# A change to a kernel

A Trainium2 kernel in raw Bass. Each change is traced through the code before it is run; then its result is given, and at the end why.

## The inputs

From the reference program:

~~~python
D_MODEL = 1024
BATCH = 1
SEQ = 256
DEPTH = 2
GRID_W = 64
CTX_LEN = 256
N_MOD = 6
NORM_EPS = 1e-6
NEG_INF = -1e30
ROPE_BASE = 10000.0
Q_BLOCK = 128
A_HEAD_DIM = 64
A_HEADS = D_MODEL // (2 * A_HEAD_DIM)
A_WIDTH = A_HEADS * A_HEAD_DIM
WIN_ROWS_MAX = 8
WIN_COLS = 16
B_WIDTH = D_MODEL // 2
B_CONV = 31
C_WIDTH = D_MODEL // 2
C_CONV = 3
D_QK_DIM = 64
D_V_DIM = 2 * D_QK_DIM
D_HEADS = D_MODEL // (4 * D_QK_DIM)
D_QK_COLS = D_HEADS * 2 * D_QK_DIM
D_WIDTH = D_HEADS * D_V_DIM
EVEN_IN = 3 * A_WIDTH + 2 * B_WIDTH
EVEN_OUT = A_WIDTH + B_WIDTH
ODD_IN = 3 * C_WIDTH + 2 * D_QK_COLS + D_WIDTH
ODD_OUT = C_WIDTH + D_WIDTH
N_GROUPS = 4
EXPERTS_PER_GROUP = 8
N_EXPERTS = N_GROUPS * EXPERTS_PER_GROUP
TOP_K = 2
D_EXPERT = D_MODEL // 4
N_EVEN = (DEPTH + 1) // 2
N_ODD = DEPTH // 2
kernel_name = "hybrid_natten_conformer_shortconv_diffattn_hmoe_dit"
_drawn_inputs = setup_inputs
def setup_inputs(seed: int = 0) -> dict:
    key = jax.random.key(seed)
    ks = iter(jax.random.split(key, 32))
    def nrm(shape, scale):
        return jax.random.normal(next(ks), shape, jnp.float32) * scale
    return {
        "x": nrm((BATCH, SEQ, D_MODEL), 1.0),
        "c": nrm((BATCH, D_MODEL), 1.0),
        "ctx": nrm((BATCH, CTX_LEN, D_MODEL), 1.0),
        "c_ctx": nrm((D_MODEL,), 1.0),
        "w_mod": nrm((DEPTH, D_MODEL, N_MOD * D_MODEL), D_MODEL ** -0.5),
        "b_mod": nrm((DEPTH, N_MOD * D_MODEL), 0.02),
        "norm_mix": 1.0 + nrm((DEPTH, D_MODEL), 0.05),
        "norm_ffn": 1.0 + nrm((DEPTH, D_MODEL), 0.05),
        "norm_final": 1.0 + nrm((D_MODEL,), 0.05),
        "even_w_in": nrm((N_EVEN, D_MODEL, EVEN_IN), D_MODEL ** -0.5),
        "even_w_out": nrm((N_EVEN, EVEN_OUT, D_MODEL), EVEN_OUT ** -0.5),
        "even_rpb": nrm((N_EVEN, A_HEADS, 2 * WIN_ROWS_MAX - 1, 2 * WIN_COLS - 1), 0.02),
        "even_dw": nrm((N_EVEN, B_CONV, B_WIDTH), B_CONV ** -0.5),
        "even_dw_b": nrm((N_EVEN, B_WIDTH), 0.01),
        "even_ln_g": 1.0 + nrm((N_EVEN, B_WIDTH), 0.05),
        "even_ln_b": nrm((N_EVEN, B_WIDTH), 0.01),
        "odd_w_in": nrm((N_ODD, D_MODEL, ODD_IN), D_MODEL ** -0.5),
        "odd_w_out": nrm((N_ODD, ODD_OUT, D_MODEL), ODD_OUT ** -0.5),
        "odd_conv": nrm((N_ODD, C_CONV, C_WIDTH), C_CONV ** -0.5),
        "odd_lambda": nrm((N_ODD, 4, D_QK_DIM), 0.1),
        "odd_subln": 1.0 + nrm((N_ODD, D_V_DIM), 0.05),
        "moe_wg": nrm((DEPTH, D_MODEL, N_GROUPS), D_MODEL ** -0.5),
        "moe_bg": nrm((DEPTH, N_GROUPS), 0.01),
        "moe_we": nrm((DEPTH, D_MODEL, N_EXPERTS), D_MODEL ** -0.5),
        "moe_be": nrm((DEPTH, N_EXPERTS), 0.01),
        "moe_w1": nrm((DEPTH, N_EXPERTS, D_MODEL, D_EXPERT), D_MODEL ** -0.5),
        "moe_w3": nrm((DEPTH, N_EXPERTS, D_MODEL, D_EXPERT), D_MODEL ** -0.5),
        "moe_w2": nrm((DEPTH, N_EXPERTS, D_EXPERT, D_MODEL), D_EXPERT ** -0.5),
    }
def setup_inputs(seed=0):
    import zlib
    import numpy as np
    out = dict(_drawn_inputs(seed))
    spreads = {}
    factors = {'even_rpb': 3.094, 'odd_subln': 2.754}
    for name, (base, spread) in spreads.items():
        noise = np.random.default_rng([zlib.crc32(name.encode()), seed]).standard_normal(out[name].shape)
        drawn = base * np.exp(spread * noise) if base else spread * noise
        out[name] = jnp.asarray(drawn.astype(out[name].dtype))
    for name, factor in factors.items():
        out[name] = (out[name] * factor).astype(out[name].dtype)
    return out
~~~

## The kernel

This version passes the check below. Parts that the changes do not touch are left out, as marked.

~~~python
from contextlib import ExitStack
import numpy as np
import concourse.bass as bass
from concourse import mybir
F32 = mybir.dt.float32
I32 = mybir.dt.int32
F16 = mybir.dt.float16
ALU = mybir.AluOpType
ACT = mybir.ActivationFunctionType
AX = mybir.AxisListType
P = 128
D = 1024
SEQ = 256
# ... lines 14 to 19 left out
NEG = -1e30
# ... lines 21 to 23 left out
PAD = TAPS // 2
# ... lines 25 to 28 left out
EXPERTS = GROUPS * PER_GROUP
BLK = 256
RING = 12
SLOT = NCH * BLK
PER_LOOP = 4
CAP = 64
NBLK = TOK // CAP
SKIP = 2048
MOD_PER_LAYER = 6
BANKS = 8
C_ID, C_SWAP, C_TRI, C_ONE, C_REV, C_IOTA, C_VAL, C_POW, C_OFF = 0, 128, 256, 384, 512, 640, 704, 720, 752
# ... lines 40 to 42 left out
def constants():
# ... lines 44 to 65 left out
    axis, half, f = (i % 64) // 32, (i % 32) // 16, i % 16
# ... lines 67 to 82 left out
def psum_plan():
# ... lines 84 to 88 left out
        for (t, h), bank in LATE_BANKS.items():
# ... lines 90 to 204 left out
    for n, (name, who, wide) in enumerate(jobs):
        if placed[name] is None:
            at += at % wide
            banks = [(at + k) % BANKS for k in range(wide)]
            at += wide
        else:
            banks = [placed[name]]
        drained[who] += 1
        plan[name] = dict(n=n, bank=banks[0], wide=wide, full=n + 1, who=who, drained=drained[who],
# ... lines 214 to 229 left out
    return at
SPARE = {0: {(1, 2): 3, (2, 2): 0, (4, 2): 4, (5, 2): 1, (7, 2): 2, (8, 2): 5},
         1: {(1, 2): 6, (3, 2): 4, (4, 2): 0, (6, 2): 1, (7, 2): 3, (9, 2): 2, (11, 0): 5}}
# ... lines 233 to 239 stand in the diff
    for e in range(EXPERTS):
        yield from ((e, 0), (e, 1))
        if e:
            yield e - 1, 2
    yield EXPERTS - 1, 2
IN_RING = {l: [w for w in order_of_use() if w not in SPARE[l]] for l in (0, 1)}
# ... lines 246 to 250 left out
def trunk(nc, A):
# ... lines 252 to 254 left out
    with ctx:
        def sb(name, shape, dt=F32):
            return ctx.enter_context(nc.sbuf_tensor(name, shape, dt))
        def sem(name):
            return ctx.enter_context(nc.semaphore(name))
        X = sb("X", [P, 4, D])
        ring = sb("ring", [P, RING, SLOT])
        RH = sb("RH", [P, 4096])
        RT = sb("RT", [P, 4096])
        RAB = sb("RAB", [P, 4096])
        G = sb("G", [P, 2, D])
        mod_rows = sb("mod_rows", [P, MOD_PER_LAYER + 2, BLK])
        modrow, grow = mod_rows[:, 0:MOD_PER_LAYER, :], mod_rows[:, MOD_PER_LAYER:, :]
        const = sb("const", [P, C_END])
        csilu = sb("csilu", [P, NCH, 32])
        zero_one = sb("zero_one", [P, 2, P], F16)
        craw = sb("craw", [P, 2, NCH])
        WR = sb("WR", [P, NCH, 64])
        RB = sb("RB", [P, GROUPS + EXPERTS])
        RM = sb("RM", [P, 2288])
        BIASF = sb("BIAS", [P, SLOT])
# ... lines 276 to 282 stand in the diff
        ps = ctx.enter_context(nc.psum_tensor("ps", [P, BANKS, 512], F32))
        ident = const[:, C_ID:C_ID + P]
        swap = const[:, C_SWAP:C_SWAP + P]
        reverse = const[:, C_REV:C_REV + P]
        ones = const[:, C_ONE:C_ONE + P]
        iota = const[:, C_IOTA:C_IOTA + CAP]
# ... lines 289 to 298 left out
        PROBS = [PR[:, :, :], G[:, 0, :].rearrange("p (h k) -> p h k", h=2), G[:, 1, :].rearrange("p (h k) -> p h k", h=2)]
# ... lines 300 to 304 left out
        Y = RAB[:, 2048:4096].rearrange("p (c t) -> p c t", c=4)
        DP = RAB[:, 2048:4096].rearrange("p (n k) -> p n k", n=4)
        Z = RM[:, :].rearrange("p (c s t) -> p c s t", c=4, s=2)
# ... lines 308 to 312 left out
        BIAS = BIASF[:, 0:1536].rearrange("p (h j k) -> p h j k", h=4, j=6)
        LAMROW, LAM_JUNK = BIASF[:, 1536:1792], BIASF[:, 1792:1920].rearrange("p (i n) -> p i n", i=2)
        COS, SIN = BIASF[:, 0:SEQ], BIASF[:, SEQ:2 * SEQ]
        GY = PR[:, 0, :]
# ... lines 317 to 321 left out
        back = [RAB[:, 0:2048], RAB[:, 2048:4096], RH[:, 2048:4096], RM[:, 0:2048]]
        XG = RH[:, 0:2048].rearrange("p (b d) -> p b d", b=4)
        YS = RH[:, 2048:3072].rearrange("p (b d) -> p b d", b=2)
        XGX, YSX = RH[:, 3072:3584], RH[:, 3584:4096]
        XT = RT[:, 0:1024].rearrange("p (b j a s) -> p b j a s", b=2, j=4, a=2)
        XTX = RT[:, 1024:1536].rearrange("p (j a s) -> p j a s", j=4, a=2)
        SA = RT[0:CAP, 1536:2048].rearrange("p (b f) -> p b f", b=2)
        HID = RT[0:CAP, 2048:2560].rearrange("p (b f) -> p b f", b=2)
# ... lines 330 to 338 stand in the diff
        sumsq = small[:, 0:20].rearrange("p (k t) -> p k t", k=5)
        root = small[:, 20:40].rearrange("p (k t) -> p k t", k=5)
# ... lines 341 to 348 stand in the diff
        rsum = small[:, 112:116]
        lam = small[:, 116:124]
        subln = small[:, 124:125]
        sublns = small[:, 125:126]
        dss = small[:, 128:136]
        droot = small[:, 136:144]
        drstd = small[:, 144:152]
        topw = small[:, 152:160].rearrange("p (t k) -> p t k", t=4)
# ... lines 357 to 369 left out
        choices, ranked = temp(272, 2, 4, EXPERTS), temp(528, 2, 4, EXPERTS)
# ... lines 371 to 421 left out
        gidx_ready, sidx_ready = sem("gidx_ready"), sem("sidx_ready")
        gathered = [sem(f"gathered{i}") for i in range(4)]
        scattered = [sem(f"scattered{i}") for i in range(2)]
# ... lines 425 to 427 left out
        y_full, y_ready = sem("y_full"), sem("y_ready")
        x_gidx, x_gathered, x_scattered = sem("x_gidx"), sem("x_gathered"), sem("x_scattered")
        x_xT_full, x_xT_ready = sem("x_xT_full"), sem("x_xT_ready")
        x_up_full, x_gate_ready, x_hid_ready = sem("x_up_full"), sem("x_gate_ready"), sem("x_hid_ready")
        x_hidT_full, x_hidT_ready = sem("x_hidT_full"), sem("x_hidT_ready")
        x_y_full, x_y_ready = sem("x_y_full"), sem("x_y_ready")
        late_zeroed = sem("late_zeroed")
        late_hot_ready, late_full, late_ready = sem("late_hot_ready"), sem("late_full"), sem("late_ready")
        most_stored, pairs_stored = sem("most_stored"), sem("pairs_stored")
        y_back = [[sem(f"y_back{t}{h}") for h in (0, 1)] for t in range(4)]
        y_scaled = sem("y_scaled")
        stored = sem("stored")
        lam_sums, lam_exp, lam_ready = sem("lam_sums"), sem("lam_exp"), sem("lam_ready")
# ... lines 441 to 448 left out
        tokens = [P * tiles_of[l] for l in (0, 1)]
        hrow = [nc.dram_tensor(f"hrow{l}", [2 * tokens[l], 512], F32).ap() for l in (0, 1)]
        gate_row = {(l, v): nc.dram_tensor(f"gate_row{l}{v}", [2, D], F32).ap() for l in (0, 1) for v in (2, 5)}
        pair_out = [nc.dram_tensor(f"pair_out{l}", [4 * tokens[l], 512], F32).ap() for l in (0, 1)]
# ... lines 453 to 478 left out
        def load_result_gate(eng):
            for half in (0, 1):
                eng.dma_start(GY[CAP * half:CAP * (half + 1), :],
                              gate_row[1, 5][0:1, 512 * half:512 * (half + 1)].broadcast_to([CAP, 512])).then_inc(ld_gate[1, 5], 16)
        def load_gate(eng, l, v):
            streams = (LATENT, CONTEXT)[:2 - l]
            eng.wait_ge(gate_stored[l, v], 16 * len(streams))
            for s in streams:
                eng.dma_start(G[:, s, :], gate_row[l, v][s:s + 1, :].broadcast_to([P, D])).then_inc(ld_gate[l, v], 16)
# ... lines 488 to 507 left out
        def router_weights(eng, l):
# ... lines 509 to 514 left out
            eng.dma_start(RB[:, 0:GROUPS], A["moe_bg"][l:l + 1, :].broadcast_to([P, GROUPS])).then_inc(ld_router[l], 16)
            eng.dma_start(RB[:, GROUPS:], A["moe_be"][l:l + 1, :].broadcast_to([P, EXPERTS])).then_inc(ld_router[l], 16)
        def gate_loaded(eng, l, v):
            eng.wait_ge(ld_gate[l, v], 16 * (2 - l))
        def chained(eng, semaphore):
            count = [0]
            def step(ins, wait=True):
                count[0] += 1
                ins.then_inc(semaphore, 1)
# ... lines 524 to 529 left out
        def _(sp):
# ... lines 531 to 557 left out
            def experts(l):
                base = at[f"moe{l}"]
                assert slots_filled[0] == base
                def weight(slot, landing, i, q, k):
                    e = i * PER_LOOP + q
                    one = slice(e, e + 1) if isinstance(e, int) else bass.ds(e, 1)
# ... lines 564 to 581 left out
                ahead = iter(IN_RING[l])
# ... lines 583 to 705 left out
        def _(pe):
            order = iter(plan)
            used = [0]
# ... lines 709 to 713 left out
            def close(mm):
                mm.then_inc(psum_full, 1)
# ... lines 716 to 718 left out
            def freed(mm):
                if free_due[0]:
                    mm.then_inc(ring_free, free_due[0])
                    free_due[0] = 0
# ... lines 723 to 874 left out
            def experts(l):
                n0, base = EXPERTS * l, at[f"moe{l}"]
# ... lines 877 to 879 left out
                def T(i, q, start=False):
                    n, b = i * PER_LOOP + (n0 + q), q % 2
                    pe.wait_ge(gathered[q % 4], (i + ((n0 + q) // 4 + 1)) * 16)
# ... lines 883 to 899 left out
                def U(i, q, start=False):
# ... lines 901 to 905 left out
                    up(w, lambda c: XT[:, b, c % 4, c // 4, :], ps[:, 2 + b, :]).then_inc(up_full, 1)
# ... lines 907 to 922 left out
                def Dn(i, q):
                    n, b = i * PER_LOOP + (n0 + q), q % 2
                    pe.wait_ge(hidT_ready, n + 1)
                    w = weight(i, q, 2)
                    down(w, lambda f: HT[:, q % 4, f, :], ps[:, 5 + b, :]).then_inc(y_full, 1)
# ... lines 928 to 935 left out
                def more(i, q, count):
                    w = [weight(i, q, k, wait=False) for k in (0, 1)]
                    bank = ps[:, 7, :]
                    with pe.If(count > 0):
                        with pe.Fori(0, count):
                            pe.wait_ge(x_y_ready, pe.snap(extras))
                            pe.reg_add(extras, extras, 1)
                            x = pe.snap(extras)
                            pe.wait_ge(x_gathered, x * 16)
                            for j in range(4):
                                mm = pe.transpose(bank[:, P * j:P * (j + 1)], XGX[:, j:512:4], ident)
                            mm.then_inc(x_xT_full, 1)
                            pe.wait_ge(x_xT_ready, x)
                            up(w, lambda c: XTX[:, c % 4, c // 4, :], bank).then_inc(x_up_full, 1)
                            pe.wait_ge(x_hid_ready, x)
                            pe.sem_inc(pe_passed, 1)
                            for f in (0, 1):
                                mm = pe.transpose(bank[:, CAP * f:CAP * (f + 1)], HIDX[:, f:BLK:2],
                                                  ident[0:CAP, 0:CAP])
                            mm.then_inc(x_hidT_full, 1)
                            pe.wait_ge(x_hidT_ready, x)
                            down(weight(i, q, 2), lambda f: HTX[:, f, :], bank).then_inc(x_y_full, 1)
                def used(i, q, ks):
                    free(sum(not isinstance(i, int) or (PER_LOOP * i + q, k) not in SPARE[l] for k in ks))
                def step(i, q, count, ahead=True):
                    if ahead:
                        T(*job_after(i, q, 1))
# ... lines 963 to 998 stand in the diff
                U(0, 0, start=(l == 0))
                emptied(1)
                T(0, 1, start=(l == 0))
# ... lines 1002 to 1005 left out
                more(0, 0, c[0])
                used(0, 0, (0, 1))
# ... lines 1008 to 1013 left out
                with pe.Fori(PEELED, LAST_GROUP) as i:
                    c = extra_counts(pe, l, i)
                    for q in range(PER_LOOP):
# ... lines 1017 to 1028 stand in the diff
            pe.wait_ge(ld_const, 16)
            for t in NORM_ORDER[0]:
                transpose_tile(0, t)
# ... lines 1032 to 1163 left out
            banks = {(t, h): open_bank("out", 0, t, h) for t in (3, 2) for h in (0, 1)}
# ... lines 1165 to 1188 left out
            def stream_T(s):
                banks = [open_bank("xT", s, i) for i in range(4)]
# ... lines 1191 to 1275 left out
            banks = {(t, h): bank_of(("out", 1, t, h)) for t in (1, 0) for h in (0, 1)}
# ... lines 1277 to 1308 left out
        def _(act):
            step = chained(act, act_step)
            def drain(out, bank, func=ACT.Copy, **kw):
# ... lines 1312 to 1318 left out
            for s in (LATENT, CONTEXT):
                act.dma_start(modrow[s:P:32, :, :],
                              A["b_mod"][0].rearrange("(v j n) -> j v n", j=4, n=BLK)).then_inc(ld_bmod, 16)
                for k, name in enumerate(("norm_mix", "norm_ffn")):
                    act.dma_start(grow[s:P:32, k, :], A[name][0].rearrange("(j n) -> j n", n=BLK)).then_inc(ld_bmod, 16)
# ... lines 1324 to 1328 left out
            def first_norm_tile(t):
                act.wait_ge(ld_x if t < 2 else ld_ctx, 16)
                step(act.activation(H[:, t, :], X[:, t, :], ACT.Square, accum_out=sumsq[:, 0, t:t + 1]))
                act.activation(root[:, 0, t:t + 1], sumsq[:, 0, t:t + 1], ACT.Sqrt,
                               scale=1.0 / D, bias=eps).then_inc(norm_root, 1)
            def squares_of(l, t, h, after=False):
# ... lines 1335 to 1343 left out
                else:
                    act.activation(root[:, k, t:t + 1], part[:, 1:2], ACT.Sqrt,
                                   scale=1.0 / D, bias=part[:, 2:3]).then_inc(norm_root, 1)
            def combine_pair(l, first):
                units = [(t, h) for t in TILE_ORDER[tiles_of[l]][first:first + 2] for h in (0, 1)]
                if first:
                    for t, h in units:
                        y = back[t][:, D * h:D * h + 512]
                        act.wait_ge(y_back[t][h], 16)
                        act.activation(y, y, ACT.Identity, scale=topw[:, t, 0:1]).then_inc(y_scaled, 1)
                for t, h in units:
                    squares_of(l, t, h, after=True)
            def stream_T(s):
                for i in (1, 3):
                    bank = full(act, "xT", s, i)
                    for r in (0, 1):
                        ins = act.activation(hT[:, 2 * i + r, SEQ * s:SEQ * (s + 1)], bank[:, SEQ * r:SEQ * (r + 1)], ACT.Identity,
                                             scale=cols[:, 2, 1, r, i, s:s + 1], bias=cols[:, 2, 0, r, i, s:s + 1])
                    ins.then_inc(act_drained, 1)
# ... lines 1363 to 1368 left out
            def modulated(l, t):
# ... lines 1370 to 1373 left out
                for j in range(4):
                    c = 4 + j
                    ins = act.activation(hT[:, c, P * t:P * (t + 1)], bank[:, P * j:P * (j + 1)], ACT.Identity,
                                         scale=cols[:, k, 1, c % 2, c // 2, s:s + 1], bias=cols[:, k, 0, c % 2, c // 2, s:s + 1])
                ins.then_inc(act_drained, 1)
# ... lines 1379 to 1403 left out
            def experts(l):
                n0 = EXPERTS * l
                def copy_xT(i, q):
                    n, b = i * PER_LOOP + (n0 + q), q % 2
                    act.wait_ge(xT_full, n + 1)
                    act.activation(XT[:, b, :, :, :].rearrange("p j a s -> p (j a s)"), ps[:, b, :],
                                   ACT.Copy).then_inc(xT_ready, 1)
                def silu(i, q):
                    n, b = i * PER_LOOP + (n0 + q), q % 2
                    act.wait_ge(up_full, n + 1)
                    act.activation(SA[:, b, :], ps[0:CAP, 2 + b, 0:BLK], ACT.Silu).then_inc(gate_ready, 1)
                def copy_y(i, q):
                    n, b = i * PER_LOOP + (n0 + q), q % 2
# ... lines 1417 to 1427 stand in the diff
                        with act.Fori(0, count):
                            act.reg_add(extras, extras, 1)
                            x = act.snap(extras)
                            act.wait_ge(x_xT_full, x)
                            act.activation(XTX.rearrange("p j a s -> p (j a s)"), bank, ACT.Copy).then_inc(x_xT_ready, 1)
                            act.wait_ge(x_up_full, x)
                            act.activation(SAX, bank[0:CAP, 0:BLK], ACT.Silu).then_inc(x_gate_ready, 1)
                            if l == 0:
                                act.wait_ge(x_y_full, x)
                                act.activation(YSX, bank, ACT.Copy).then_inc(x_y_ready, 1)
                def one(i, q, count, ahead=True):
                    if ahead:
                        copy_xT(*job_after(i, q, 1))
                    silu(i, q)
                    more(q, count)
                    if l == 0:
                        copy_y(i, q - 1)
                copy_xT(0, 0)
                silu(0, 0)
                copy_xT(0, 1)
                act.wait_ge(extra_ready, l + 1)
                c = extra_counts(act, l, 0)
                more(0, c[0])
                for q in range(1, PER_LOOP):
                    one(0, q, c[q])
                with act.Fori(1, LAST_GROUP) as i:
                    c = extra_counts(act, l, i)
                    for q in range(PER_LOOP):
# ... lines 1456 to 1466 stand in the diff
                first_norm_tile(t)
            act.wait_ge(ld_c, 64)
            act.activation(csilu[:, :, 0:2], craw[:, :, :].rearrange("p s c -> p c s"), ACT.Silu).then_inc(c_silu, 1)
# ... lines 1470 to 1489 left out
            for f in (0, 1):
                bank = full(act, "u", 0, f)
                for s in (LATENT, CONTEXT):
                    ins = act.activation(Z[:, f, s, PAD:PAD + SEQ], bank[:, SEQ * s:SEQ * (s + 1)], ACT.Identity,
                                         bias=first_shift[:, 2 * f + s:2 * f + s + 1])
                ins.then_inc(act_drained, 1)
            def exps(n):
# ... lines 1497 to 1499 left out
                for hh in (0, 1):
                    ins = act.activation(PROBS[n % 3][:, hh, keys], bank[:, hh, keys], ACT.Exp, bias=nmax[:, 2 * n + hh:2 * n + hh + 1],
                                         accum_out=sums[:, 2 * (n % 4) + hh:2 * (n % 4) + hh + 1])
                ins.then_inc(act_drained, 1)
# ... lines 1504 to 1580 left out
            def diff_exps(n):
                act.wait_ge(max_ready, UNITS + n + 1)
                for m in (0, 1):
                    drain(DP[:, 2 * (n % 2) + m, :], ps[:, plan["DS", n, m]["bank"], :], ACT.Exp,
# ... lines 1585 to 1633 left out
        def _(dve):
# ... lines 1635 to 1642 left out
            def modulation(l, v):
# ... lines 1644 to 1649 left out
                if v in (1, 4):
                    drained(dve, "mod", l, v)
                    dve.scalar_tensor_tensor(out=modrow[:, v, :], in0=modrow[:, v, :], scalar=1.0,
                                             in1=grow[:, v // 4, :], op0=ALU.add, op1=ALU.mult).then_inc(row_scale, 1)
# ... lines 1654 to 1669 left out
            def modulated(l, t):
# ... lines 1671 to 1674 left out
                for c in range(4):
                    ins = dve.tensor_scalar(hT[:, c, P * t:P * (t + 1)], bank[:, P * c:P * (c + 1)],
# ... lines 1677 to 1739 left out
            def route(l):
# ... lines 1741 to 1746 left out
                for k in (0, 1):
                    step(dve.tensor_tensor(rows_of[:, k * T:(k + 1) * T, :, :],
                                           choices[:, k, 0:T, :].unsqueeze(2).broadcast_to([P, T, 2, EXPERTS]),
                                           const[:, C_VAL + 8 * k:C_VAL + 8 * k + 2 * T].rearrange("p (t v) -> p t v", v=2)
                                           .unsqueeze(3).broadcast_to([P, T, 2, EXPERTS]), ALU.mult), wait=False)
                bank = full(dve, "rank", l)
                step(dve.tensor_tensor(ranked[:, :, 0:T, :], choices[:, :, 0:T, :],
                                       bank[:, 0:EXPERTS * T].rearrange("p (t e) -> p t e", t=T).unsqueeze(1)
                                       .broadcast_to([P, 2, T, EXPERTS]), ALU.mult), wait=False)
# ... lines 1756 to 1760 left out
                def hot(j):
# ... lines 1762 to 1764 left out
                    dve.scalar_tensor_tensor(
# ... lines 1766 to 1768 left out
                        op1=ALU.is_equal).then_inc(slot_hot, 1)
# ... lines 1770 to 1786 left out
                step(dve.tensor_scalar(idx[:, 1:n_blocks, 0, :], later[:, :, 0, :], const[:, C_OFF:C_OFF + 1], None, ALU.add), wait=False)
                step(dve.tensor_scalar(idx[:, 0, 1, :], bank[:, 0:EXPERTS], const[:, C_OFF + 1:C_OFF + 2], None, ALU.add), wait=False)
                done(dve.tensor_scalar(idx[:, 1:n_blocks, 1, :], later[:, :, 1, :], const[:, C_OFF + 1:C_OFF + 2], None, ALU.add))
# ... lines 1790 to 1793 left out
                step(dve.tensor_reduce(gsum[:, 0:T], rexp[:, 0:T, :], AX.X, ALU.add))
                step(dve.scalar_tensor_tensor(out=gsum[:, 0:T], in0=rexp[:, 4, 0:T], scalar=1.0, in1=gsum[:, 0:T],
                                              op0=ALU.add, op1=ALU.mult))
# ... lines 1797 to 1803 stand in the diff
                                       .rearrange("p (k t) -> p k t", k=2)[:, :, 0:2].unsqueeze(3).broadcast_to(of_token), ALU.mult))
                dve.tensor_tensor(late_of, late_by_choice[:, :, 0, :, :], late_by_choice[:, :, 1, :, :], ALU.add).then_inc(routed, 1)
            extras = dve.alloc_register("dve_extras")
            dve.reg_mov(extras, 0)
            def experts(l):
                n0 = EXPERTS * l
                def hidden(i, q):
                    n, b = i * PER_LOOP + (n0 + q), q % 2
                    dve.wait_ge(gate_ready, n + 1)
                    dve.tensor_tensor(HID[:, b, :], SA[:, b, :], ps[CAP:P, 2 + b, 0:BLK], ALU.mult).then_inc(hid_ready, 1)
                def copy_hT(i, q):
                    n, b = i * PER_LOOP + (n0 + q), q % 2
                    dve.wait_ge(hidT_full, n + 1)
                    dve.tensor_copy(HT[:, q % 4, :, ::-1], ps[:, 4, P * b:P * (b + 1)]
                                    .rearrange("p (f s) -> p f s", f=2)).then_inc(hidT_ready, 1)
                def more(q, count):
                    bank = ps[:, 7, :]
                    with dve.If(count > 0):
                        with dve.Fori(0, count):
                            dve.reg_add(extras, extras, 1)
                            x = dve.snap(extras)
                            dve.wait_ge(x_gate_ready, x)
                            dve.tensor_tensor(HIDX, SAX, bank[CAP:P, 0:BLK], ALU.mult).then_inc(x_hid_ready, 1)
                            dve.wait_ge(x_hidT_full, x)
                            dve.tensor_copy(HTX.rearrange("p f s -> p (f s)"), bank[:, 0:P]).then_inc(x_hidT_ready, 1)
                            if l == 1:
                                dve.wait_ge(x_y_full, x)
                                dve.tensor_tensor(YSX, bank, GY, ALU.mult).then_inc(x_y_ready, 1)
                def gated_y(i, q):
                    n, b = i * PER_LOOP + (n0 + q), q % 2
# ... lines 1834 to 1850 stand in the diff
                    more(q, count)
                    if l == 1:
                        gated_y(i, q - 1)
                if l == 1:
                    dve.wait_ge(ld_gate[1, 5], 32)
                hidden(0, 0)
                dve.wait_ge(extra_ready, l + 1)
                c = extra_counts(dve, l, 0)
                more(0, c[0])
                for q in range(1, PER_LOOP):
                    one(0, q, c[q])
                with dve.Fori(1, LAST_GROUP) as i:
                    c = extra_counts(dve, l, i)
# ... lines 1864 to 1875 stand in the diff
                        for h in (0, 1):
                            half = slice(512 * h, 512 * (h + 1))
                            dve.wait_ge(y_back[t][h], 32)
                            step(dve.scalar_tensor_tensor(out=X[:, t, half], in0=back[t][:, D * h + 512:D * (h + 1)],
                                                          scalar=topw[:, t, 1:2], in1=X[:, t, half],
                                                          op0=ALU.mult, op1=ALU.add))
                    for h in (0, 1):
                        half = slice(512 * h, 512 * (h + 1))
# ... lines 1884 to 1888 left out
                        dve.wait_ge(y_back[t][h], 16)
# ... lines 1890 to 1905 left out
            def stream_T(s):
                for i in (0, 2):
                    bank = full(dve, "xT", s, i)
                    for r in (0, 1):
                        ins = dve.tensor_scalar(hT[:, 2 * i + r, SEQ * s:SEQ * (s + 1)], bank[:, SEQ * r:SEQ * (r + 1)],
# ... lines 1911 to 1958 left out
            def maxima(n):
# ... lines 1960 to 1969 left out
                dve.tensor_scalar(nmax[:, 2 * n:2 * n + 2], small[:, 96:98], -1.0, None, ALU.mult).then_inc(max_ready, 1)
# ... lines 1971 to 1991 left out
            for ct in range(4):
                ins = dve.scalar_tensor_tensor(out=Y[:, ct, :], in0=bank, scalar=-1.0 / 512, in1=Y[:, ct, :],
                                               op0=ALU.mult, op1=ALU.add)
                ins.then_inc(centred, 1)
# ... lines 1996 to 2021 left out
            normed_tile(1, 1)
            norm_and_logits(0, (3, 2))
# ... lines 2024 to 2029 stand in the diff
            context_pair()
            for t in (3, 2):
# ... lines 2032 to 2039 left out
            def diff_maxima(n):
                banks = [full(dve, "DS", n, m) for m in (0, 1)]
                for m in (0, 1):
                    step(dve.tensor_reduce((m1, m2)[m], banks[m], AX.X, ALU.max), wait=False)
                step.sync()
                dve.tensor_scalar(nmax[:, 2 * n:2 * n + 2], small[:, 96:98], -1.0, None, ALU.mult).then_inc(max_ready, 1)
# ... lines 2046 to 2120 left out
        def _(pool):
# ... lines 2122 to 2124 left out
            pool.memset(grow[:, :, :], 0.0).then_inc(zeroed, 1)
            pool.memset(RM[:, :], 0.0).then_inc(z_clear, 1)
            def mask(h):
                pool.wait_ge(ld_bias[h % 4], 32 * (h // 4 + 1))
                for half in (0, 1):
# ... lines 2130 to 2133 left out
                    ins = pool.affine_select(out=hi, in_=hi, compare_op=ALU.is_ge, fill=NEG, base=54,
# ... lines 2135 to 2137 left out
                    else:
                        ins.then_inc(bias_ready, 1)
# ... lines 2140 to 2142 left out
            def experts(l):
                n0 = EXPERTS * l
                pool.wait_ge(h_stored, 16 * (4 if l == 0 else 6))
                drained(pool, "slots", l, 0)
                def first_gather(q):
                    pool.indirect_dma_start(out=XG[:, q, :], out_offset=None, in_=hrow[l],
                                            in_offset=bass.IndirectOffsetOnAxis(ap=idx[:, 0, 0, q:q + 1], axis=0),
                                            bounds_check=2 * tokens[l] - 1, oob_is_err=False).then_inc(gathered[q], 16)
                def gather(i, q):
# ... lines 2152 to 2154 left out
                    col = idx[:, 0, 0, e:e + 1] if isinstance(e, int) else idx[:, 0, 0, bass.ds(e, 1)]
# ... lines 2156 to 2158 left out
                    pool.indirect_dma_start(out=XG[:, q % 4, :], out_offset=None, in_=hrow[l],
                                            in_offset=bass.IndirectOffsetOnAxis(ap=GIDX[q % 4], axis=0),
                                            bounds_check=2 * tokens[l] - 1, oob_is_err=False).then_inc(gathered[q % 4], 16)
                def scatter(i, q):
                    n, b = i * PER_LOOP + (n0 + q), q % 2
                    pool.wait_ge(y_ready, n + 1)
# ... lines 2165 to 2175 stand in the diff
                        pool.indirect_dma_start(out=pair_out[l],
                                                out_offset=bass.IndirectOffsetOnAxis(ap=idx[:, 0, 1, e:e + 1], axis=0),
                                                in_=YS[:, 1, :], in_offset=None, bounds_check=4 * tokens[l] - 1,
                                                oob_is_err=False).then_inc(late_zeroed, 16)
# ... lines 2180 to 2182 left out
                def fetch(e, k):
# ... lines 2184 to 2190 left out
                    pool.indirect_dma_start(out=XGX, out_offset=None, in_=hrow[l],
                                            in_offset=bass.IndirectOffsetOnAxis(ap=GIDXX, axis=0),
                                            bounds_check=2 * tokens[l] - 1, oob_is_err=False).then_inc(x_gathered, 16)
                def finish():
# ... lines 2195 to 2198 left out
                    pool.indirect_dma_start(out=pair_out[l],
                                            out_offset=bass.IndirectOffsetOnAxis(ap=SIDXX, axis=0),
                                            in_=YSX, in_offset=None, bounds_check=4 * tokens[l] - 1,
                                            oob_is_err=False).then_inc(x_scattered, 16)
                def ahead(i, q, count):
                    with pool.If(count > 0):
                        fetch(i * PER_LOOP + q, 0)
                def more(i, q, count):
                    with pool.If(count > 0):
                        with pool.If(count > 1):
                            with pool.Fori(0, count - 1) as k:
                                finish()
                                fetch(i * PER_LOOP + q, k + 1)
                        finish()
                def one(i, q, counts, first=False):
                    more(i, q, counts[q])
                    if q + 1 < PER_LOOP:
                        ahead(i, q + 1, counts[q + 1])
                    else:
                        ahead(i + 1, 0, extra_counts(pool, l, i + 1)[0])
                    gather(i + 1, q)
                    if not first:
                        scatter(i, q - 1)
# ... lines 2222 to 2227 left out
                for q in range(PER_LOOP):
                    one(0, q, counts, first=(q == 0))
                with pool.Fori(1, LAST_GROUP) as i:
                    counts = extra_counts(pool, l, i)
                    for q in range(PER_LOOP):
                        one(i, q, counts)
                counts = extra_counts(pool, l, LAST_GROUP)
                for q in range(PER_LOOP):
# ... lines 2236 to 2254 stand in the diff
            for b in (0, 1):
                for f in (0, 1):
                    ct = 2 * b + f
                    drained(pool, "g", b, f)
                    z = Z[:, ct, :, PAD:PAD + SEQ]
# ... lines 2260 to 2282 left out
~~~

## The check

Each version is built for the chip and then run in the instruction-level simulator with its race detector on. The run must end, and the outputs must be finite and agree with the reference within bounds. A version can fail by a data race, a semaphore race, a deadlock, NaN or inf, wrong values, a read of memory that it has not written, or a refusal by the build. The simulator fills memory that was never written with NaN and refuses most reads of bytes that still belong to an earlier tile.

## Change 1, to the kernel above

~~~diff
--- before.py
+++ after.py
@@ -233,7 +233,7 @@
 MOE_SLOTS = [3 * EXPERTS - len(SPARE[l]) for l in (0, 1)]
 LAST_GROUP = EXPERTS // PER_LOOP - 1
 PEELED = 3
-LATE = (EXPERTS - 2, EXPERTS - 1)
+LATE = (EXPERTS - 3, EXPERTS - 2, EXPERTS - 1)
 LATE_TILES = (1, 0)
 LATE_BANKS = {(1, 0): 0, (1, 1): 1, (0, 0): 2, (0, 1): 4}
 def order_of_use():
@@ -276,7 +276,7 @@
         PR = sb("PR", [P, 2, 512])
         chan = sb("chan", [P, 4, 40])
         cols = sb("cols", [P, 4, 2, 2, 4, 2])
-        small = sb("small", [P, 216])
+        small = sb("small", [P, 228])
         idx = sb("idx", [P, NBLK, 2, EXPERTS], I32)
         sidx = sb("sidx_all", [P, 24], I32)
         extra_i = sb("extra_i", [1, 2, EXPERTS // PER_LOOP], I32)
@@ -330,9 +330,10 @@
         SAX, HIDX = RT[0:CAP, 2560:2816], RT[0:CAP, 2816:3072]
         HT = RT[:, 3456:3968].rearrange("p (b f s) -> p b f s", b=4, f=2)
         HTX = RT[:, 3328:3456].rearrange("p (f s) -> p f s", f=2)
-        late_hot = BIASF[:, 512:1024].rearrange("p (t e n) -> p t e n", t=2, e=2)
-        late_T = BIASF[:, 1024:1536].rearrange("p (t e n) -> p t e n", t=2, e=2)
-        first_weight = BIASF[:, 1536:1792].rearrange("p (t n) -> p t n", t=2)
+        late_hot = BIASF[:, 512:1280].rearrange("p (t e n) -> p t e n", t=2, e=3)
+        late_T = BIASF[:, 1280:2048].rearrange("p (t e n) -> p t e n", t=2, e=3)
+        first_weight = grow[:, 0, :].rearrange("p (t n) -> p t n", t=2)
+        late_rows = [XG[:, 0, :], YS[:, 0, :], YS[:, 1, :]]
         GIDX = [sidx[:, 2 * b:2 * b + 1] for b in range(4)]
         SIDX = [sidx[:, 8 + 2 * b:9 + 2 * b] for b in range(2)]
         GIDXX, SIDXX = sidx[:, 12:13], sidx[:, 14:15]
@@ -341,8 +342,8 @@
         rstd = small[:, 40:60].rearrange("p (k t) -> p k t", k=5)
         eps = small[:, 60:61]
         nmax = small[:, 64:96]
-        late_by_choice = small[:, 64:80].rearrange("p (v k t e) -> p v k t e", v=2, k=2, t=2)
-        late_of = small[:, 80:88].rearrange("p (v t e) -> p v t e", v=2, t=2)
+        late_by_choice = small[:, 64:88].rearrange("p (v k t e) -> p v k t e", v=2, k=2, t=2)
+        late_of = small[:, 216:228].rearrange("p (v t e) -> p v t e", v=2, t=2)
         m1 = small[:, 96:97]
         m2 = small[:, 97:98]
         sums = small[:, 100:108]
@@ -963,36 +964,45 @@
                     Hd(i, q - 1)
                     U(i, q)
                     if isinstance(i, int) and (i, q) == (LAST_GROUP, 1):
-                        pe.wait_ge(late_ready, l + 1)
+                        late_slots(1, LATE_TILES[1])
+                        pe.wait_ge(late_ready, 2 * l + 2)
                     more(i, q, count)
                     used(i, q, (0, 1))
                     Dn(i, q - 1)
                     used(i, q - 1, (2,))
-                def late_slots():
+                def late_slots(n, t):
                     bank = ps[:, 7, :]
                     pe.wait_ge(x_y_ready, pe.snap(extras))
-                    pe.wait_ge(late_hot_ready, l + 1)
-                    for t in (0, 1):
-                        for e in (0, 1):
-                            at_bank = P * (2 * t + e)
-                            mm = pe.transpose(bank[:, at_bank:at_bank + P], late_hot[:, t, e, :], ident)
-                            freed(mm)
+                    pe.wait_ge(late_hot_ready, 2 * l + n + 1)
+                    if n:
+                        pe.wait_ge(late_ready, 2 * l + n)
+                    for e in range(len(LATE)):
+                        mm = pe.transpose(bank[:, P * e:P * (e + 1)], late_hot[:, t, e, :], ident)
+                        freed(mm)
                     mm.then_inc(late_full, 1)
+                def late_added(banks, t, e):
+                    pe.wait_ge(y_ready, n0 + LATE[e] + 1)
+                    for h in (0, 1):
+                        p = slice(CAP * h, CAP * (h + 1))
+                        mm = pe.matmul(banks[t, h], late_T[p, t, e, :], late_rows[e][p, :], start=(e == 0), stop=False)
+                        freed(mm)
+                def first_choices(banks, t):
+                    for h in (0, 1):
+                        pe.wait_ge(y_back[t][h], 16 * (l + 1))
+                        close(pe.matmul(banks[t, h], first_weight[:, t, :], back[t][:, D * h:D * h + 512],
+                                        start=False, stop=True))
                 def late_results():
                     banks = {(t, h): open_bank("late", l, t, h) for t, h in LATE_BANKS}
-                    pe.wait_ge(late_ready, l + 1)
-                    for t in LATE_TILES:
-                        for e, expert in enumerate(LATE):
-                            pe.wait_ge(y_ready, n0 + expert + 1)
-                            for h in (0, 1):
-                                p = slice(CAP * h, CAP * (h + 1))
-                                mm = pe.matmul(banks[t, h], late_T[p, t, e, :], YS[p, expert % 2, :],
-                                               start=(e == 0), stop=False)
-                                freed(mm)
-                        for h in (0, 1):
-                            pe.wait_ge(y_back[t][h], 16 * (l + 1))
-                            close(pe.matmul(banks[t, h], first_weight[:, t, :], back[t][:, D * h:D * h + 512],
-                                            start=False, stop=True))
+                    late_added(banks, 1, 0)
+                    Dn(LAST_GROUP, PER_LOOP - 1)
+                    used(LAST_GROUP, PER_LOOP - 1, (2,))
+                    late_added(banks, 1, 1)
+                    late_added(banks, 0, 0)
+                    late_added(banks, 0, 1)
+                    late_added(banks, 1, 2)
+                    first_choices(banks, 1)
+                    late_added(banks, 0, 2)
+                    first_choices(banks, 0)
                 emptied(0)
                 T(0, 0, start=(l == 0))
                 emptied(2)
@@ -1017,12 +1027,10 @@
                         step(i, q, c[q])
                 c = extra_counts(pe, l, LAST_GROUP)
                 step(LAST_GROUP, 0, c[0])
-                late_slots()
+                late_slots(0, LATE_TILES[0])
                 for q in range(1, PER_LOOP):
                     step(LAST_GROUP, q, c[q], ahead=(q + 1 < PER_LOOP))
                 Hd(LAST_GROUP, PER_LOOP - 1)
-                Dn(LAST_GROUP, PER_LOOP - 1)
-                used(LAST_GROUP, PER_LOOP - 1, (2,))
                 late_results()
                 pe.wait_ge(y_ready, n0 + EXPERTS)
                 pe.wait_ge(x_y_ready, pe.snap(extras))
@@ -1417,11 +1425,17 @@
                     act.wait_ge(y_full, n + 1)
                     act.wait_ge(scattered[b], (i * 2 + (n0 + q) // 2) * 16)
                     if isinstance(i, int) and PER_LOOP * i + q == 1:
-                        act.wait_ge(late_zeroed, 32)
+                        act.wait_ge(late_zeroed, 16 * len(LATE))
                     act.activation(YS[:, b, :], ps[:, 5 + b, :], ACT.Copy).then_inc(y_ready, 1)
-                def late_slots():
-                    act.wait_ge(late_full, l + 1)
-                    act.activation(late_T.rearrange("p t e n -> p (t e n)"), ps[:, 7, :], ACT.Copy).then_inc(late_ready, 1)
+                def copy_late_y(e):
+                    act.wait_ge(y_full, n0 + LATE[e] + 1)
+                    if e:
+                        act.wait_ge(scattered[e - 1], (n0 // 2 + LAST_GROUP * 2 + 2 - e) * 16)
+                    act.activation(late_rows[e], ps[:, 5 + LATE[e] % 2, :], ACT.Copy).then_inc(y_ready, 1)
+                def late_slots(n, t):
+                    act.wait_ge(late_full, 2 * l + n + 1)
+                    act.activation(late_T[:, t, :, :].rearrange("p e n -> p (e n)"), ps[:, 7, 0:P * len(LATE)],
+                                   ACT.Copy).then_inc(late_ready, 1)
                 def more(q, count):
                     bank = ps[:, 7, :]
                     with act.If(count > 0):
@@ -1456,11 +1470,21 @@
                         one(i, q, c[q])
                 c = extra_counts(act, l, LAST_GROUP)
                 one(LAST_GROUP, 0, c[0])
-                late_slots()
+                late_slots(0, LATE_TILES[0])
                 for q in range(1, PER_LOOP):
-                    one(LAST_GROUP, q, c[q], ahead=(q + 1 < PER_LOOP))
+                    if q + 1 < PER_LOOP:
+                        copy_xT(LAST_GROUP, q + 1)
+                    silu(LAST_GROUP, q)
+                    if q == 1:
+                        late_slots(1, LATE_TILES[1])
+                    more(q, c[q])
+                    if l == 0:
+                        if q == 1:
+                            copy_y(LAST_GROUP, 0)
+                        else:
+                            copy_late_y(q - 2)
                 if l == 0:
-                    copy_y(LAST_GROUP, PER_LOOP - 1)
+                    copy_late_y(2)
                 table(ACT.Sqrt)
             act.wait_ge(dve_zeroed, 1)
             for t in TILE_ORDER[4]:
@@ -1797,7 +1821,7 @@
                 step(dve.reciprocal(topw[:, 0:T, 0], gsum[:, 0:T]))
                 dve.wait_ge(extra_ready, l + 1)
                 step(dve.tensor_tensor(topw[:, 0:T, 1], rexp[:, 4, 0:T], topw[:, 0:T, 0], ALU.mult))
-                of_late, of_token = choices[:, :, 0:2, LATE[0]:EXPERTS], [P, 2, 2, 2]
+                of_late, of_token = choices[:, :, 0:2, LATE[0]:EXPERTS], [P, 2, 2, len(LATE)]
                 step(dve.tensor_tensor(late_by_choice[:, 0, :, :, :], of_late, topw[:, 0:2, :].rearrange("p t k -> p k t")
                                        .unsqueeze(3).broadcast_to(of_token), ALU.mult), wait=False)
                 step(dve.tensor_tensor(late_by_choice[:, 1, :, :, :], of_late, rank_of[:, 0:2 * T]
@@ -1834,17 +1858,20 @@
                     dve.wait_ge(y_full, n + 1)
                     dve.wait_ge(scattered[b], (i * 2 + (n0 + q) // 2) * 16)
                     if isinstance(i, int) and PER_LOOP * i + q == 1:
-                        dve.wait_ge(late_zeroed, 64)
+                        dve.wait_ge(late_zeroed, 32 * len(LATE))
                     dve.tensor_tensor(YS[:, b, :], ps[:, 5 + b, :], GY, ALU.mult).then_inc(y_ready, 1)
-                def late_slots():
+                def gated_late_y(e):
+                    dve.wait_ge(y_full, n0 + LATE[e] + 1)
+                    if e:
+                        dve.wait_ge(scattered[e - 1], (n0 // 2 + LAST_GROUP * 2 + 2 - e) * 16)
+                    dve.tensor_tensor(late_rows[e], ps[:, 5 + LATE[e] % 2, :], GY, ALU.mult).then_inc(y_ready, 1)
+                def late_slots(t):
                     dve.wait_ge(routed, l + 1)
-                    for t in (0, 1):
-                        for e in (0, 1):
-                            dve.tensor_scalar(late_hot[:, t, e, :].rearrange("p (h n) -> p h n", h=2),
-                                              iota[:, ::-1].unsqueeze(1).broadcast_to([P, 2, CAP]),
-                                              late_of[:, 1, t, e:e + 1], late_of[:, 0, t, e:e + 1], ALU.is_equal, ALU.mult)
-                        ins = dve.tensor_scalar(first_weight[:, t, :], ident, topw[:, t, 0:1], None, ALU.mult)
-                    ins.then_inc(late_hot_ready, 1)
+                    for e in range(len(LATE)):
+                        dve.tensor_scalar(late_hot[:, t, e, :].rearrange("p (h n) -> p h n", h=2),
+                                          iota[:, ::-1].unsqueeze(1).broadcast_to([P, 2, CAP]),
+                                          late_of[:, 1, t, e:e + 1], late_of[:, 0, t, e:e + 1], ALU.is_equal, ALU.mult)
+                    dve.tensor_scalar(first_weight[:, t, :], ident, topw[:, t, 0:1], None, ALU.mult).then_inc(late_hot_ready, 1)
                 def one(i, q, count):
                     copy_hT(i, q - 1)
                     hidden(i, q)
@@ -1864,12 +1891,21 @@
                     for q in range(PER_LOOP):
                         one(i, q, c[q])
                 c = extra_counts(dve, l, LAST_GROUP)
-                late_slots()
-                for q in range(PER_LOOP):
-                    one(LAST_GROUP, q, c[q])
+                for t in LATE_TILES:
+                    late_slots(t)
+                one(LAST_GROUP, 0, c[0])
+                for q in range(1, PER_LOOP):
+                    copy_hT(LAST_GROUP, q - 1)
+                    hidden(LAST_GROUP, q)
+                    more(q, c[q])
+                    if l == 1:
+                        if q == 1:
+                            gated_y(LAST_GROUP, 0)
+                        else:
+                            gated_late_y(q - 2)
                 copy_hT(LAST_GROUP, PER_LOOP - 1)
                 if l == 1:
-                    gated_y(LAST_GROUP, PER_LOOP - 1)
+                    gated_late_y(2)
             def late_pair(l):
                 for t in LATE_TILES:
                     if l == 1:
@@ -2024,6 +2060,7 @@
             route(0)
             experts(0)
             late_pair(0)
+            dve.wait_ge(scattered[1], 16 * (EXPERTS // 2 - 1))
             for t in (1, 0):
                 normed_tile(2, t)
             stream_T(LATENT)
@@ -2165,11 +2202,17 @@
                     e = i * PER_LOOP + q
                     col = idx[:, 0, 1, e:e + 1] if isinstance(e, int) else idx[:, 0, 1, bass.ds(e, 1)]
                     pool.tensor_copy(SIDX[b], col).then_inc(sidx_ready, 1)
-                    pool.wait_ge(sidx_ready, n + 1)
+                    pool.wait_ge(sidx_ready, n + 1 - len(LATE) * l)
                     pool.sem_inc(pool_passed, 1)
                     pool.indirect_dma_start(out=pair_out[l], out_offset=bass.IndirectOffsetOnAxis(ap=SIDX[b], axis=0),
                                             in_=YS[:, b, :], in_offset=None, bounds_check=4 * tokens[l] - 1,
                                             oob_is_err=False).then_inc(scattered[b], 16)
+                def late_scatter(e):
+                    pool.wait_ge(y_ready, n0 + LATE[e] + 1)
+                    pool.indirect_dma_start(out=pair_out[l],
+                                            out_offset=bass.IndirectOffsetOnAxis(ap=idx[:, 0, 1, LATE[e]:LATE[e] + 1], axis=0),
+                                            in_=late_rows[e], in_offset=None, bounds_check=4 * tokens[l] - 1,
+                                            oob_is_err=False).then_inc(scattered[LATE[e] % 2], 16)
                 def late_zeros():
                     step(pool.memset(YS[:, 1, :], 0.0))
                     for e in LATE:
@@ -2236,19 +2279,19 @@
                     more(LAST_GROUP, q, counts[q])
                     if q + 1 < PER_LOOP:
                         ahead(LAST_GROUP, q + 1, counts[q + 1])
-                    if q + 1 < PER_LOOP:
+                    if q < 2:
                         scatter(LAST_GROUP, q - 1)
-                pool.wait_ge(late_zeroed, 32 * (l + 1))
+                pool.wait_ge(late_zeroed, 16 * len(LATE) * (l + 1))
                 for b in (0, 1):
-                    pool.wait_ge(scattered[b], 16 * ((n0 + EXPERTS) // 2 - 1))
+                    pool.wait_ge(scattered[b], 16 * ((n0 + EXPERTS) // 2 - 1 - b))
                 stored(pool.snap(extras))
                 pool.sem_inc(most_stored, 1)
                 if l == 0:
                     for t in LATE_TILES:
                         for h in (0, 1):
                             pool.wait_ge(y_back[t][h], 16)
-                    for q in (PER_LOOP - 2, PER_LOOP - 1):
-                        scatter(LAST_GROUP, q)
+                    for e in range(len(LATE)):
+                        late_scatter(e)
                     for b in (0, 1):
                         pool.wait_ge(scattered[b], 16 * EXPERTS // 2)
                     pool.sem_inc(pairs_stored, 1)
~~~

### Trace

**1. Hunks in order.**
- `LATE` grows from (30, 31) to (29, 30, 31).
- `small` grows from 216 to 228 words.
- `late_hot` becomes BIASF 512:1280 and `late_T` 1280:2048. `first_weight` moves to `grow[:, 0, :]`. `late_rows` = XG[:,0], YS[:,0], YS[:,1].
- `late_by_choice` becomes small 64:88 and `late_of` 216:228.
- PE: `late_slots(n, t)` runs once per tile in bank 7. `late_added` and `first_choices` are split out, and `Dn(7,3)` moves inside `late_results`.
- ACT: the `late_zeroed` wait is 48. `copy_late_y` is new, and `late_slots` runs twice.
- DVE: router slices are 3 wide, `gated_late_y` is new, there are two `late_slots` calls, and a new wait on `scattered[1]` follows `late_pair(0)`.
- Pool: `sidx_ready` wait is offset, `late_scatter` is new, and the final counts change.

**2. Shapes.** `late_hot` needs 2*3*128 = 768 words, and 512+768 = 1280. `late_T` also needs 768 and ends at 2048, which is SLOT (8*256). `first_weight` needs 2*128 = 256, the width of `grow[:, 0, :]`. `late_by_choice` is 2*2*2*3 = 24 and `late_of` is 2*2*3 = 12. The broadcast `[P, 2, 2, len(LATE)]` matches `choices[:, :, 0:2, 29:32]`. Three transposes fill 384 of bank 7's 512 columns, and ACT copies `0:P * len(LATE)`. All agree.

**3. Space, in bytes per partition.** X 16384, ring 98304, RH/RT/RAB 49152, G 8192, mod_rows 8192, csilu 1024, zero_one 512, craw 64, WR 2048, RB 144, RM 9152, BIAS 8192, PR 4096, chan 640, cols 512, small 912, idx 2048, sidx 96, extra_i 64. The sum is 209728. The last printed group of `const` starts at 752, so at least 754 words, 3016 bytes, giving at least 212744 against about 208 KiB usable. A few 32-byte roundings still fit. C_END itself is not printed.

**4. Is `grow[:, 0]` still needed when `first_weight` lands there?** `modulation` uses `grow[:, v // 4, :]`, so row 0 serves v=1 only. `stream_T`, which follows `late_pair(0)` and `normed_tile(2, t)`, consumes layer 1's shift and scale, which points to layer 1's v=1 being done before `experts(0)`. The loading lines are left out, so nothing is charged here. `late_T` newly covers LAM_JUNK (1792:1920), whose schedule is also left out.

**5. Bank 7 handshake, layer 0.** DVE raises `late_hot_ready` to 1 (t=1) and 2 (t=0). PE `late_slots(0, 1)` waits 1 and raises `late_full` to 1; ACT copies and raises `late_ready` to 1. In step (7,1), after `U(7,1)`, PE waits `late_hot_ready` 2 and `late_ready` 1, transposes t=0, then waits `late_ready` 2 before `more`. ACT runs `silu(7,1)`, `late_slots(1, 0)`, then `more`, the same order. Layer 1 uses 3 and 4. No cycle, and no second writer of bank 7.

**6. Late rows and y banks.** ACT at q=2 waits `y_full` 30, raised by `Dn(7,1)` in PE's step (7,2). Bank is 5+29%2 = 6, correct. XG slot 0 last held expert 28's rows; PE's `T(7,0)` read them earlier in PE order, so y_full 30 covers that read. At q=3, e=1 waits `scattered[0]` >= (0+14+2-1)*16 = 240: even experts 0..28 make 15 scatters. e=2 waits `scattered[1]` >= 14*16 = 224: odd experts 1..27 make 14. In layer 1 the counts are 31 and 30, being 16+15 and 16+14. These agree.

**7. Does moving `Dn(7,3)` deadlock?** `late_added(banks, 1, 0)` waits `y_ready` 30. ACT supplies it after `Dn(7,1)`, already issued. That wait also covers the drain of bank 6, which `Dn(7,3)` overwrites. Bank 4 is written by t=0 h=1 only after `Dn(7,3)` waited `hidT_ready` 32, so DVE's copy is finished. Bank 2 was last read for expert 30, covered by `Hd(7,2)`'s input. PE closes the late banks in the order (1,0), (1,1), (0,0), (0,1), as `LATE_BANKS` lists them. No cycle.

**8. Pool counts.** Layer 0's `scatter` covers experts 0..28, 29 calls, so layer 1's first waits 33-3 = 30 on `sidx_ready`, and the increment makes 30. Zero scatters raise `late_zeroed` to 48, then 96, matching ACT's 48 and DVE's 96. The waits before `stored` are 240 for b=0 and 224 for b=1, totals of what was issued. No waiter on `pool_passed` is printed.

**9. The last scatters of layer 0.** Pool runs `late_scatter(0)`, (1), (2) in a row. Each waits only `y_ready` (30, 31, 32). The targets are `scattered[LATE[e] % 2]`: expert 29 on `scattered[1]`, 30 on `scattered[0]`, 31 on `scattered[1]`. Two DMAs therefore share `scattered[1]`, taking it from 224 to 240 and to 256. Is anything between them? ACT's `copy_late_y(2)` waited `scattered[1]` only for 224, and Pool waits on no completion until 256.

**10. Who waits between those values?** DVE's new `dve.wait_ge(scattered[1], 16 * (EXPERTS // 2 - 1))` asks for 240. It means to show that expert 29's scatter has finished reading XG[:,0] (RH 0:512) before `normed_tile(2, t)` may overwrite RH. The Trainium skill's DMA page says SWDGE's 16 engines each post their own +1, and that two DMAs in flight on one semaphore let a lower count be reached by the later one's early completions. It orders nothing for sharing a queue. Expert 31's increments can supply part of the 16 while 29's read is still open. The threshold has more than one set of increments able to meet it.

**11. Was this possible before?** Formerly the last two scatters used different semaphores and Pool waited for both totals. Within the loop each scatter on a slot waits `y_ready`, itself behind that slot's earlier completion. `gathered` has four semaphores for four slots. The shared semaphore with an intermediate wait is new.

**12. Another reader of RH 0:512.** `squares_of` on ACT also runs near `late_pair`; where its square output lands is left out. If in H, it would race with expert 29's scatter, as ACT gained no wait. That is only a possibility.

**13. Weighing.** Shapes, space, bank order and totals hold on the printed lines. The fault found is DVE's wait for 240 on `scattered[1]`, with experts 29 and 31 both outstanding on it. A detector would be expected to report that as a semaphore race, possibly with a data race on XG[:,0] behind it. The remaining doubt is whether the simulator treats the two scatters as ordered.

Verdict before the run: it fails with a semaphore race (chance of passing: 30 in 100).

### Result

The version failed with a semaphore race.

~~~text
SemaphoreRace: DVE (I-9775) waits for semaphore $191 scattered1 >= 240, which can be met by Pool (I-12399) (incremented it to 240) and also by Pool (I-12407) (incremented it to 256): on hardware the wait may pass after either.
~~~

## Trying a fix

Step 10 found it: DVE's wait for `scattered1` >= 240 can be met by Pool's I-12399 (expert 29) or I-12407 (expert 31, to 256). The wait must count both scatters. Raising it to 256 leaves no uncounted one in flight and needs no new semaphore.

~~~diff
--- before.py
+++ after.py
@@ -2061,5 +2061,5 @@
             experts(0)
             late_pair(0)
-            dve.wait_ge(scattered[1], 16 * (EXPERTS // 2 - 1))
+            dve.wait_ge(scattered[1], 16 * (EXPERTS // 2))
             for t in (1, 0):
                 normed_tile(2, t)
~~~

Layer 0 raises `scattered[1]` sixteen times, so 256 is reached exactly, and layer 1's first odd scatter follows DVE's wait through `y_ready`. No deadlock is expected: `late_pair(0)` already needed expert 31's row and the `y_back` loads, and Pool needs nothing more from DVE. The remaining risk is a hidden data race on `XG[:, 0, :]` from ACT's `squares_of`, or a left-out waiter on `pool_passed`. A pass is more likely than not. Chance of passing: 77 in 100.

The patched version passed the check.

The run confirms that 256 on `scattered[1]` leaves no race in the simulator; the patched version was not run on a chip. The patch adds more order than needed: DVE's tiles now also wait for expert 31's scatter, giving up that overlap. "The wait must count both scatters" is too strong, since a Pool wait for 240 before expert 31's scatter would also do. What `late_pair(0)` needs rests partly on left-out lines.

## Why change 1 failed

The deciding rule is in the message and on the Trainium skill's DMA page: completions of two DMAs in flight on one semaphore mix, so an intermediate count does not say which has landed. Before the change both late rows lay in `YS`. No late scatter read `XG[:, 0, :]`, and DVE had no wait on an intermediate count here.

On a chip the wait may pass on part of expert 31's increments while expert 29's scatter still reads `XG[:, 0, :]`. Harm is likely if the tiles after the wait overwrite RH, whose write lines are left out; not run.

The trace in hindsight. Steps 9 and 10 decided it. Step 10's "It orders nothing for sharing a queue" is too broad: within one ring, one queue of one DMA engine, a later packet's write comes after an earlier packet's read. Nothing is ordered across the 16 engines, so two increments from one engine can stand in for a missing one from another, and the count of 240 stays ambiguous. Step 5 is false in "no second writer of bank 7": PE's `more` also writes `ps[:, 7, :]`. It is ordered by the `x_y_ready` wait before the transposes and by `late_ready` 2 before `more`. The remaining printed numbers recount, the space sum of 209728 included. Step 3 (the end of `const`), step 4 (who still needs `grow`) and step 12 (where `squares_of` writes) rested on left-out lines. The patched version changes no layout and adds no ACT wait, and it passed, so the build accepts the space and the simulator reports no such race there. That settles nothing about the chip.

To carry over. When a change moves DMAs onto a semaphore or issues two of them back to back, check each wait for a count above what the semaphore held before the two and below the total after both: with both in flight, that count identifies neither. Ways to mend a wait meant for one are a semaphore of its own, a second DMA that is ordered after that wait or after the first DMA's completion, or a count that covers both.
